# A change to a kernel

A Trainium2 kernel in raw Bass. Each change is traced through the code before it is run; then its result is given, and at the end why.

## The inputs

From the reference program:

~~~python
D_MODEL = 1024
BATCH = 1
SEQ = 256
DEPTH = 1
PLE_DIM = 256
GMLP_WIDTH = 1024
GMLP_GROUPS = 8
GMLP_CHUNK = 128
MOBA_HEADS = 8
MOBA_HEAD_DIM = 128
MOBA_WIDTH = MOBA_HEADS * MOBA_HEAD_DIM
MOBA_BLOCK = 256
MOBA_TOPK = 3
MOBA_QCHUNK = 32
REL_BUCKETS = 32
REL_MAX_DISTANCE = 1024
PEER_HEADS = 8
PEER_N_KEYS = 128
PEER_N_EXPERTS = PEER_N_KEYS * PEER_N_KEYS
PEER_TOPK = 16
PEER_KEY_DIM = 256
PEER_KEY_HALF = PEER_KEY_DIM // 2
PEER_TOK_CHUNK = 128
IN_WIDTHS = (GMLP_WIDTH, GMLP_WIDTH, MOBA_WIDTH, MOBA_WIDTH, MOBA_WIDTH, D_MODEL, D_MODEL)
IN_TOTAL = sum(IN_WIDTHS)
LN_EPS = 1e-5
NEG_INF = -1e30
_first_inputs = first_inputs
_narrow_inputs = first_inputs
DEPTH_2 = 2
N_MIXERS = 3
HEAD_DIM = 64
N_HEADS = D_MODEL // HEAD_DIM
D_FF = 4 * D_MODEL
ROPE_THETA = 10000.0
NORM_EPS = 1e-6
NEG_INF_2 = -1e30
NSA_KV_GROUPS = 4
NSA_CMP_LEN = 32
NSA_CMP_STRIDE = 16
NSA_CMP_HIDDEN = 4 * HEAD_DIM
NSA_SEL_LEN = 64
NSA_TOP_N = 16
NSA_WINDOW = 512
NSA_SEL_QBLOCK = 32
def setup_inputs(seed=0):
    out = dict(first_inputs(seed))
    for name, value in second_inputs(seed + 1).items():
        if name != "x":
            out[name + "_2"] = value
    for name, value in third_inputs(seed + 2).items():
        if name != "x":
            out[name + "_3"] = value
    return out
def setup_inputs(seed=0):
    import zlib
    import numpy as np
    out = dict(_drawn_inputs(seed))
    spreads = {}
    factors = {'norm_g_2': 8.0,
     'nsa_cmp_pos_2': 6.475,
     'fox_b_f_2': 3.433,
     'c_3': 3.462,
     'ada_w_3': 3.309,
     'ada_b_3': 8.0,
     'norm1_w_3': 8.0,
     'norm2_w_3': 8.0,
     'final_norm_w_3': 7.536,
     'm_w_in_3': 7.485,
     'm_i_bias_3': 24.396,
     'm_f_bias_3': 8.0,
     'm_conv_w_3': 8.0,
     'm_conv_b_3': 64.0,
     'm_norm_w_3': 8.0,
     'm_w_out_3': 7.55,
     'h_w_in_3': 6.355,
     'h_norm_w_3': 64.0,
     'h_w_out_3': 6.298,
     'ffn_w_gate_3': 6.019,
     'ffn_w_up_3': 5.619,
     'ffn_w_down_3': 5.657,
     'moe_router_3': 8.0,
     'moe_w_gate_3': 8.0,
     'moe_w_up_3': 7.524,
     'moe_w_down_3': 7.494}
    for name, (base, spread) in spreads.items():
        noise = np.random.default_rng([zlib.crc32(name.encode()), seed]).standard_normal(out[name].shape)
        drawn = base * np.exp(spread * noise) if base else spread * noise
        out[name] = jnp.asarray(drawn.astype(out[name].dtype))
    for name, factor in factors.items():
        out[name] = (out[name] * factor).astype(out[name].dtype)
    return out
~~~

## The kernel

This version passes the check below. Parts that the changes do not touch are left out, as marked.

~~~python
import math
from contextlib import ExitStack, contextmanager
import concourse.bass as bass
import numpy as np
from concourse import mybir
F32 = mybir.dt.float32
F32R = mybir.dt.float32r
BF16 = mybir.dt.bfloat16
U32 = mybir.dt.uint32
ALU = mybir.AluOpType
ACT = mybir.ActivationFunctionType
AX = mybir.AxisListType
P = 128
TOKENS = 256
TT = TOKENS // P
D = 1024
DK = D // P
CHUNK = 4096
RING = 4
WIDE = 512
NEG = -1e30
ALPHA = 2.0 ** 0.25
LN_EPS = 1e-5
RMS_EPS = 1e-6
# ... lines 25 to 144 left out
    bias = np.concatenate([toeplitz[:, :P, :P], toeplitz[:, P:, :]], 2).transpose(1, 0, 2).reshape(P, -1)
# ... lines 146 to 191 left out
    def __init__(self, eng, sem):
        self.eng, self.sem, self.n = eng, sem, 0
# ... lines 194 to 242 left out
    def wait(self, eng, c, turn=None):
# ... lines 244 to 252 left out
    def __init__(self, stream, kinds, hi, lo, high_ready, split, block_used):
        self.stream, self.hi, self.lo = stream, hi, lo
        self.high_ready, self.split, self.block_used = high_ready, split, block_used
        self.blocks = [(stream.taken + n, kind, q) for n, kind in enumerate(kinds) if kind != "." for q in range(4)]
        self.n_high = self.n_low = self.n_used = 0
# ... lines 258 to 283 left out
        c, _, q = self.blocks[b]
# ... lines 285 to 298 left out
def build(nc, d, widths, offsets):
    ctx = ExitStack()
    with ctx:
# ... lines 302 to 305 left out
        def sbuf(name, shape, dt=F32, mem=ctx):
            return mem.enter_context(buffer(name, shape, dt))
# ... lines 308 to 319 left out
        hT = sbuf("hT", [P, DK, TOKENS])
        n_cols = max(o + n for o, n in offsets["cols"].values())
        cols = sbuf("cols", [P, n_cols])
        ident = sbuf("ident", [P, P])
# ... lines 324 to 330 stand in the diff
        loaded = [ctx.enter_context(nc.semaphore(f"chunk_loaded_{i}")) for i in range(RING)]
# ... lines 332 to 338 left out
        def col(name, n=0, rows=P):
            o = offsets["cols"][name][0] + n
            return cols[0:rows, o:o + 1]
# ... lines 342 to 345 left out
        def product_t(pe, rhs, blocks, at, ready, freed, banks=4):
# ... lines 347 to 360 left out
        def product_n(pe, lhsT, at, ready, freed, tiles=TT, k_tiles=DK):
# ... lines 362 to 375 left out
        PARTS = ("high_ready", "split", "block_used")
# ... lines 377 to 386 left out
        def parts_t(pe, weights, x_parts, at, ready, freed, x_ready=None):
# ... lines 388 to 404 left out
        def parts_n(pe, weights, x_parts, at, ready, freed, x_ready=None):
# ... lines 406 to 424 left out
        def bank_n(at, n=WIDE):
            return ps[:, 4 + 2 * (at % 2):6 + 2 * (at % 2), 0:n]
        ALL_T = [(n * P, P) for n in range(4)]
        def keep_warm(pe, n, bank):
            columns = ones[:].bitcast(BF16)
            for _ in range(n):
                pe.matmul(ps[:, bank, :], columns[:, 0:P], columns, start=True, stop=True, skip_group_check=True)
        def transposes(pe, src, ready, freed, blocks=DK, banks=4, first=0):
            for b in range(blocks):
# ... lines 434 to 437 left out
                last.then_inc(ready, 1)
        stats = sbuf("stats", [P, TT, 2, 6])
# ... lines 440 to 450 stand in the diff
        def halves(ap):
            return ap.rearrange("p (c n) -> p c n", c=2)
# ... lines 453 to 485 stand in the diff
# ... lines 486 to 498 left out
            for t in range(TT):
                last = dve.scalar_tensor_tensor(out[:, t, :], y[:, t, :], rstd[:, t:t + 1], b, ALU.mult, ALU.add)
# ... lines 501 to 536 stand in the diff
                    else:
                        dve.wait_ge(self.act_hi, b // 2 + 1)
                        dve.tensor_tensor(self.parts[1][:, b, :], hT[:, b, :], self.parts[0][:, b, :],
                                          ALU.subtract).then_inc(self.ready, 1)
        with signals("x_loaded", "pool_step") as (x_loaded, pool_step), nc.Block() as block:
# ... lines 542 to 549 left out
            def _(pool):
# ... lines 551 to 556 stand in the diff
                pool.affine_select(out=ident[:], in_=ident[:], compare_op=ALU.not_equal, fill=1.0, base=0,
# ... lines 558 to 567 left out
        def mixers(mem):
# ... lines 569 to 581 left out
                def _(sp):
                    sp.dma_start(buf[:], d["mix"]).then_inc(params_loaded, 16)
                    stream.feed(sp, 10)
                    sp.dma_start(x[:], d["x"]).then_inc(x_loaded, 16)
                    sp.wait_ge(x_loaded, 16)
# ... lines 587 to 643 left out
                def _(sp):
                    sp.dma_start(buf_rel[:], d["rel"]).then_inc(rel_loaded, 16)
                    sp.wait_ge(rel_loaded, 16)
# ... lines 647 to 666 left out
                def _(pool):
                    for g in range(8):
                        pool.wait_ge(mixed_read, g + 1)
                        pool.tensor_tensor(uT[:, g, :], uT[:, g, :], gate[:, g % 2, :], ALU.mult).then_inc(gated, 1)
# ... lines 671 to 689 left out
            with signals("g_ready", "g_read", "t_ready", "t_read", "summed", "part_hi", "part_ready", "u_ready", *PARTS,
# ... lines 691 to 696 left out
                def _(sp):
                    stream.feed(sp, 8)
# ... lines 699 to 744 left out
                def _(pool):
                    for b in range(DK):
                        pool.wait_ge(t_read, DK + b + 1)
# ... lines 748 to 756 stand in the diff
                block = own.enter_context(nc.Block())
                @block.sync
                def _(sp):
                    sp.dma_start(buf_ln[:], d["ln1"]).then_inc(params_loaded, 16)
                    stream.feed(sp, 2)
# ... lines 762 to 771 left out
                def _(dve):
                    step = Chain(dve, dve_step)
                    weights.low(dve, 8)
                    for at in range(2):
                        dve.wait_ge(n_ready, at + 1)
                        for t in range(TT):
# ... lines 778 to 780 left out
                            if at == 1:
                                step(last)
                                dve.tensor_scalar(less_mean[:, t:t + 1], row_sum[:, t, 0:1], row_sum[:, t, 1:2], -1.0 / D,
                                                  ALU.add, ALU.mult).then_inc(mean_ready, 1)
# ... lines 785 to 798 stand in the diff
                act.wait_ge(turned, b + 1)
                act.activation(out[:, b, :], ps[:, b % 4, 0:TOKENS], ACT.Copy).then_inc(turned_read, 1)
        class HeadsT:
            SIGNALS = ("o_high_ready", "o_ready")
            def __init__(self, parts):
                self.parts = parts
            def begin(self, sems, mem):
                self.high_ready, self.ready = sems
            def turn(self, pe):
                pe.wait_ge(self.ready, 4)
            def high(self, act):
                for b in range(4):
                    act.activation(self.parts[0][:, 2 * b:2 * b + 2, :], ps[:, 4 + b, :].rearrange("p (k n) -> p k n", k=2),
                                   ACT.Copy).then_inc(self.high_ready, 1)
            def low(self, dve):
                for b in range(4):
                    dve.wait_ge(self.high_ready, b + 1)
                    o = slice(2 * b, 2 * b + 2)
                    dve.tensor_tensor(self.parts[1][:, o, :], ps[:, 4 + b, :].rearrange("p (k n) -> p k n", k=2),
                                      self.parts[0][:, o, :], ALU.subtract).then_inc(self.ready, 2)
            def operands(self, dve, weights):
# ... lines 820 to 827 stand in the diff
                    scored, scores_read, biased, exped, probs_ready, probs_turned, turned_copied, weighted, dve_step), \
                    ExitStack() as mem:
# ... lines 830 to 899 left out
        def feed_forward(kind, tiles, act_func, x_parts, gates=1, starts=True, stops=True, scale_by=None, work=None,
# ... lines 901 to 912 left out
            with signals("up_ready", "acted", "scaled_ready", "full_ready", "high_ready", "hidden_ready", "down_done",
# ... lines 914 to 1022 left out
                def _(act):
# ... lines 1024 to 1044 left out
                            split_down(j + 1, i)
# ... lines 1046 to 1056 stand in the diff
                        dve.wait_ge(up_hi_ready, later(j + 1, i))
                        dve.tensor_tensor(up_lo[:, j % 2, :], raw(j)[:, 0:n_up], up_hi[:, j % 2, :], ALU.subtract).then_inc(up_split, 1)
# ... lines 1059 to 1116 left out
                        step(j)
# ... lines 1118 to 1127 stand in the diff
# ... lines 1128 to 1161 left out
                    def _(sp):
                        sp.dma_start(buf[:], d["peer"]).then_inc(params_loaded, 16)
                        stream.feed(sp, 7)
# ... lines 1165 to 1233 left out
                    def _(act):
                        for n in range(TT * groups // 4):
                            act.wait_ge(scored, n + 1)
                            act.activation(score[:, n // 4, n % 4 * 4:n % 4 * 4 + 4, :],
                                           ps[:, n % 4, :].rearrange("p (b n) -> p b n", b=4), ACT.Copy).then_inc(score_read, 1)
                    @block.gpsimd
                    def _(pool):
                        pool.iota(key_no[:], pattern=[[1, KEYS]], base=0, channel_multiplier=0,
                                  allow_small_or_imprecise_dtypes=True)
# ... lines 1243 to 1258 left out
                    def _(sp):
                        stream.feed(sp, len(SEARCH_CHUNKS))
# ... lines 1261 to 1343 left out
            with ExitStack() as dense:
# ... lines 1345 to 1353 left out
# ... lines 1354 to 1361 stand in the diff
                def _(sp):
                    for g in range(ADA_ROWS // BIAS_ROWS):
                        sp.dma_start(mod[g * BAND + ADA_ROWS:(g + 1) * BAND, :],
                                     d["ada"][g * BIAS_ROWS:(g + 1) * BIAS_ROWS, :]).then_inc(bias_loaded, 16)
                    sp.wait_ge(bias_loaded, 16 * (ADA_ROWS // BIAS_ROWS))
                @block.tensor
                def _(pe):
                    keep_warm(pe, 40, 0)
                @block.vector
                def _(dve):
                    step = Chain(dve, dve_step)
                    for t in range(TT):
# ... lines 1374 to 1388 stand in the diff
# ... lines 1389 to 1414 left out
                def _(sp):
                    stream.feed(sp, len(SPREAD_CHUNKS))
# ... lines 1417 to 1507 left out
        def early_down(acted_of, gates, work):
            full = work[:, 1]
            first = stream.taken
            with signals("full_ready", "high_ready", "hidden_ready", "down_done", "down_hi_ready", "down_split") as (
# ... lines 1512 to 1518 left out
                def _(sp):
                    stream.feed(sp, EARLY // 4)
# ... lines 1521 to 1561 left out
                def _(pe):
# ... lines 1563 to 1585 left out
# ... lines 1586 to 1598 stand in the diff
                if beside is not None:
                    beside.begin(sems[len(PARTS):])
# ... lines 1601 to 1603 left out
                    def _(sp):
                        stream.feed(sp, 2)
# ... lines 1606 to 1620 left out
                def _(act):
# ... lines 1622 to 1644 stand in the diff
                        mixer.operands(dve, weights)
                        dve.wait_ge(n_ready, 1)
# ... lines 1647 to 1673 stand in the diff
            x_parts = token_parts(mem)
            with ExitStack() as mix:
# ... lines 1676 to 1688 left out
                with signals("params_loaded", "t_ready", "t_read", "n_ready", "n_read", "pool_step", "rot_made", "rotated", "with_sin",
# ... lines 1690 to 1695 left out
                    norm = PreNorm(lambda b: col("norm_g", b), x_parts, sems[len(PARTS):], own)
                    block = own.enter_context(nc.Block())
                    @block.sync
                    def _(sp):
                        sp.dma_start(buf[:], d["nsa"]).then_inc(params_loaded, 16)
                        stream.feed(sp, 6)
                        sp.wait_ge(params_loaded, 16)
                    @block.tensor
                    def _(pe):
# ... lines 1705 to 1714 left out
                        for c in range(4):
# ... lines 1716 to 1721 stand in the diff
# ... lines 1722 to 1737 left out
# ... lines 1738 to 1745 stand in the diff
# ... lines 1746 to 1755 left out
                    def _(dve):
# ... lines 1757 to 1783 left out
# ... lines 1784 to 1790 stand in the diff
# ... lines 1791 to 1827 left out
                    def _(sp):
                        stream.feed(sp, 2)
# ... lines 1830 to 1968 left out
                attention(16, scores, logits, lambda i, g, s: v_tok[:, s, of(i)[2], 2 * of(i)[0] + g, :], out,
                          lambda i, g: False, gate=gate)
                post_norm(p["post1"], mixer=HeadsT(x_parts))
            feed_forward("relu2", MLP_TILES, ACT.Relu, x_parts,
                         normalise=lambda *place: PreNorm(lambda b: col("norm_g", DK + b), x_parts, *place))
            post_norm(p["post2"])
        def fox(mem, buf_end):
            buf, p = params("fox", mem)
            x_parts = token_parts(mem)
            with ExitStack() as mix:
# ... lines 1979 to 1986 left out
                with signals("params_loaded", "t_ready", "t_read", "n_ready", "n_read", "act_step", "dve_step", "summed",
# ... lines 1988 to 1991 left out
                    norm = PreNorm(lambda b: col("norm_g", 2 * DK + b), x_parts, sems[len(PARTS):], own, xhat=v)
# ... lines 1993 to 1996 left out
                    def _(sp):
# ... lines 1998 to 2000 left out
                        sp.wait_ge(params_loaded, 32)
                    @block.tensor
# ... lines 2003 to 2008 stand in the diff
# ... lines 2009 to 2025 left out
# ... lines 2026 to 2033 stand in the diff
                                act.activation(forget[:, 0], ps[0:HEADS_B, 0, 0:TOKENS], ACT.Identity,
                                               bias=col("b_f", rows=HEADS_B)).then_inc(t_read, 1)
# ... lines 2036 to 2052 left out
                    def _(dve):
# ... lines 2054 to 2073 left out
                        for n in range(2):
                            dve.wait_ge(n_ready, n + 1)
# ... lines 2076 to 2082 stand in the diff
                        pool.affine_select(out=pick[:], in_=pick[:], compare_op=ALU.not_equal, fill=-1.0, base=0,
# ... lines 2084 to 2100 left out
                          lambda i, a: i % 2 == 0)
                biases.close()
                post_norm(p["post1"], mixer=HeadsT(x_parts))
# ... lines 2104 to 2113 stand in the diff
                    gated_y = mixer.squares
# ... lines 2115 to 2121 left out
                    def _(pe):
                        beside.select(pe)
                if mixer is not None:
                    @block.sync
                    def _(sp):
                        stream.feed(sp, 2)
# ... lines 2128 to 2135 left out
                def _(act):
                    if mixer is not None:
# ... lines 2138 to 2142 left out
                        for c in range(2):
# ... lines 2144 to 2155 stand in the diff
                        mixer.operands(dve, weights)
# ... lines 2157 to 2174 left out
                    def _(sp):
                        sp.dma_start(*ahead).then_inc(ahead_loaded, 16)
                        sp.wait_ge(ahead_loaded, 16)
        class GateRows:
            SIGNALS = ("repeated", "repeated_read")
            def __init__(self, layer, gates):
                self.rows = [layer * 12 + piece * 2 + half for piece in (2, 5) for half in range(2)]
                self.gates = [gate[:, half * WIDE:half * WIDE + WIDE] for gate in gates for half in range(2)]
# ... lines 2183 to 2196 left out
            def __init__(self, shifts, gates, gain):
                super().__init__(0, gates)
                self.shifts, self.gain = shifts, gain
# ... lines 2200 to 2226 left out
            def __init__(self, o, gate, first_w, parts):
                self.o, self.gate, self.first_w, self.parts = o, gate, first_w, parts
# ... lines 2229 to 2280 left out
        def mlstm(mem, x_parts, normalise):
# ... lines 2282 to 2290 left out
            with ExitStack() as conv, signals(
# ... lines 2292 to 2317 left out
                def _(sp):
                    stream.feed(sp, 7)
                @block.tensor
                def _(pe):
# ... lines 2322 to 2363 left out
                    for p in range(n_pairs):
# ... lines 2365 to 2369 left out
                        for h in (2 * p, 2 * p + 1):
                            pe.wait_ge(near_ready, h + 1)
                            pe.wait_ge(far_ready, h + 1)
                            for b in range(3):
                                last = pe.transpose(ps[:, 2 + h % 2, b * P:b * P + P], probs[h][:, b * P:b * P + P], ident[:])
                            last.then_inc(probs_turned, 1)
# ... lines 2376 to 2383 stand in the diff
                        if at in (4, 5):
                            act.activation(gate_t[:, at - 4], ps[lanes, at % 4, 0:TOKENS], ACT.Identity,
# ... lines 2386 to 2501 left out
# ... lines 2502 to 2508 stand in the diff
            return HeadNorm(v, out_gate, 0, x_parts)
        def hgrn2(mem, normalise):
# ... lines 2511 to 2538 left out
            with own, signals("t_ready", "t_read", "n_ready", "n_read", "g_copied", "act_step", "dve_step", "diff_ready", "exped",
# ... lines 2540 to 2548 left out
                def _(sp):
                    stream.feed(sp, 8)
                @block.tensor
                def _(pe):
# ... lines 2553 to 2556 left out
                    for n in range(4):
# ... lines 2558 to 2565 stand in the diff
# ... lines 2566 to 2588 left out
                def _(dve):
# ... lines 2590 to 2624 left out
# ... lines 2625 to 2631 stand in the diff
# ... lines 2632 to 2748 left out
        def mixture(normalise, scratch):
            with signals("logits_ready", "nat_ready", "nat_high", "nat_split", "shares_ready", "exped", "assigned_ready", "ranked",
# ... lines 2751 to 3068 left out
                def _(act):
# ... lines 3070 to 3116 left out
                    for g in range(tiles):
# ... lines 3118 to 3132 left out
                        if g + 1 < tiles:
# ... lines 3134 to 3139 stand in the diff
                    step = Chain(pool, pool_step)
                    pool.iota(number[:], pattern=[[1, EXPERTS]], base=0, channel_multiplier=0, allow_small_or_imprecise_dtypes=True)
                    pool.iota(position, pattern=[[1, P]], base=1, channel_multiplier=0, allow_small_or_imprecise_dtypes=True)
# ... lines 3143 to 3149 stand in the diff
                fox(own, buf_end)
# ... lines 3151 to 3172 left out
# ... lines 3173 to 3188 stand in the diff
                def _(sp):
                    for t in range(TT):
                        sp.wait_ge(normed, t + 1)
                        sp.dma_start(d["out"][:, t, :], x[:, t, :]).then_inc(stored, 16)
                    sp.wait_ge(stored, 16 * TT)
# ... lines 3194 to 3204 left out
    for section, parts in _param_layout(a).items():
# ... lines 3206 to 3224 left out
~~~

## The check

Each version is built for the chip and then run in the instruction-level simulator with its race detector on. The run must end, and the outputs must be finite and agree with the reference within bounds. A version can fail by a data race, a semaphore race, a deadlock, NaN or inf, wrong values, a read of memory that it has not written, or a refusal by the build. The simulator fills memory that was never written with NaN and refuses most reads of bytes that still belong to an earlier tile.

## Change 1, to the kernel above

~~~diff
--- before.py
+++ after.py
@@ -324,7 +324,8 @@
         ones = sbuf("ones", [P, TOKENS])
         mask = sbuf("mask", [P, TRI])
         eps_ln = sbuf("eps_ln", [P, 1])
-        minus_half = sbuf("minus_half", [P, 16])
+        eps_rms = sbuf("eps_rms", [P, 1])
+        minus_half = sbuf("minus_half", [P, TT])
         mod = sbuf("mod", [P, WIDE])
         band_row = sbuf("band_row", [P, BAND])
         ps = ctx.enter_context(nc.psum_tensor("ps", [P, 8, WIDE], F32))
@@ -440,11 +441,11 @@
         moments = sbuf("moments", [P, TT, 2])
         squares = sbuf("squares", [P, TT, 2])
         x_squares = sbuf("x_squares", [P, TT, 2])
-        x_square_parts = [1]
         row_sum = sbuf("row_sum", [P, TT, 2])
         less_mean = sbuf("less_mean", [P, TT])
         root_of_one = sbuf("root_of_one", [P, 1])
         spare = sbuf("spare", [P, TT])
+        x_root, y_root, first_half = moments[:, :, 0], moments[:, :, 1], spare
         rstd = sbuf("rstd", [P, TT])
         def y_banks(t):
             return ps[:, 4 + 2 * t:6 + 2 * t, :]
@@ -453,33 +454,33 @@
         def power(pool, var_ready, rstd_ready):
             pool.wait_ge(var_ready, 1)
             pool.tensor_tensor(rstd[:], spare[:], minus_half[:, 0:TT], ALU.pow).then_inc(rstd_ready, 1)
-        def token_powers(pool, var_ready, rstd_ready):
-            for t in range(TT):
-                pool.wait_ge(var_ready, t + 1)
-                pool.tensor_tensor(rstd[:, t:t + 1], spare[:, t:t + 1], minus_half[:, 0:1], ALU.pow).then_inc(rstd_ready, 1)
+        def warm_root(act):
+            act.activation(root_of_one[:], ones[:, 0:1], ACT.Sqrt)
+        def invert(dve, root, rooted, t, inverted):
+            dve.wait_ge(rooted, t + 1)
+            dve.reciprocal(rstd[:, t:t + 1], root[:, t:t + 1]).then_inc(inverted, 1)
+            dve.wait_ge(inverted, t + 1)
         def mean_square(act, out, of, to):
             return act.activation(out, of, ACT.Square, scale=D ** -0.5, accum_out=to)
-        def variance(dve, sums, t, parts):
-            if parts == 2:
-                return dve.tensor_scalar(spare[:, t:t + 1], sums[:, t, 0:1], sums[:, t, 1:2], RMS_EPS, ALU.add, ALU.add)
-            return dve.tensor_scalar(spare[:, t:t + 1], sums[:, t, 0:1], RMS_EPS, None, ALU.add)
-        def square_x(act, x_ready, junk, t):
+        def square_x(act, x_ready, junk, t, x_squared):
             act.wait_ge(x_ready, t + 1)
-            mean_square(act, junk[:, t, :], x[:, t, :], x_squares[:, t, 0:1])
-        def center(act, mean_ready, junk, squared):
+            mean_square(act, junk[:, t, :], x[:, t, :], x_squares[:, t, 0:1]).then_inc(x_squared, 1)
+            act.wait_ge(x_squared, t + 1)
+            act.activation(x_root[:, t:t + 1], x_squares[:, t, 0:1], ACT.Sqrt, bias=eps_rms[:])
+        def center(act, mean_ready, junk, squared, rooted):
             for t in range(TT):
                 act.wait_ge(mean_ready, t + 1)
                 act.activation(junk(t), halves(x[:, t, :]), ACT.Square, bias=less_mean[:, t:t + 1],
                                accum_out=squares[:, t, 0:1]).then_inc(squared, 1)
-        def norm_rows(dve, z, g, b, mean_ready, squared, var_ready, rstd_ready, weighed, normed):
+                act.wait_ge(squared, t + 1)
+                act.activation(y_root[:, t:t + 1], squares[:, t, 0:1], ACT.Sqrt, scale=1.0 / D, bias=eps_ln[:]).then_inc(rooted, 1)
+        def norm_rows(dve, z, g, b, mean_ready, rooted, inverted, weighed, normed):
             for t in range(TT):
                 dve.wait_ge(mean_ready, t + 1)
                 dve.scalar_tensor_tensor(z[:, t, :], x[:, t, :], less_mean[:, t:t + 1], g, ALU.add, ALU.mult).then_inc(weighed, 1)
-                dve.wait_ge(squared, t + 1)
-                dve.tensor_scalar(spare[:, t:t + 1], squares[:, t, 0:1], 1.0 / D, LN_EPS, ALU.mult, ALU.add).then_inc(var_ready, 1)
             for t in range(TT):
+                invert(dve, y_root, rooted, t, inverted)
                 dve.wait_ge(weighed, t + 1)
-                dve.wait_ge(rstd_ready, t + 1)
                 dve.scalar_tensor_tensor(x[:, t, :], z[:, t, :], rstd[:, t:t + 1], b, ALU.mult, ALU.add).then_inc(normed, 1)
         def layer_norm(dve, step, y, g, b, out, var_ready, rstd_ready, between=lambda n: None):
             for t in range(TT):
@@ -501,36 +502,44 @@
                 between(2 + t)
             return last
         class PreNorm:
-            SIGNALS = ("x_var_ready", "x_rstd_ready", "x_scaled", "x_turned", "x_turned_read", "x_act_hi",
-                       "x_part_hi", "x_part_ready")
+            SIGNALS = ("x_inverted", "x_scaled", "x_turned", "x_turned_read", "x_act_hi", "x_part_hi", "x_part_ready")
             def __init__(self, gain, x_parts, sems, mem, bias=None, xhat=None):
                 self.gain, self.bias, self.parts = gain, bias, x_parts
-                (self.var_ready, self.rstd_ready, self.scaled, self.turned, self.turned_read, self.act_hi,
-                 self.part_hi, self.ready) = sems
+                self.inverted, self.scaled, self.turned, self.turned_read, self.act_hi, self.part_hi, self.ready = sems
                 self.xhat = sbuf("xhat", [P, TT, D], mem=mem) if xhat is None else xhat
+            def turned_block(self, b):
+                return ps[:, 4 + b // 2, b % 2 * TOKENS:b % 2 * TOKENS + TOKENS]
             def scale(self, dve):
+                dve.reciprocal(rstd[:], x_root[:]).then_inc(self.inverted, 1)
+                dve.wait_ge(self.inverted, 1)
                 for t in range(TT):
-                    variance(dve, x_squares, t, x_square_parts[0]).then_inc(self.var_ready, 1)
+                    dve.tensor_scalar(self.xhat[:, t, :], x[:, t, :], rstd[:, t:t + 1], None, ALU.mult).then_inc(self.scaled, 1)
+            def turn(self, pe):
+                keep_warm(pe, 7, 0)
                 for t in range(TT):
-                    dve.wait_ge(self.rstd_ready, t + 1)
-                    dve.tensor_scalar(self.xhat[:, t, :], x[:, t, :], rstd[:, t:t + 1], None, ALU.mult).then_inc(self.scaled, 1)
-            def power(self, pool):
-                token_powers(pool, self.var_ready, self.rstd_ready)
-            def turn(self, pe):
-                keep_warm(pe, 11, 0)
-                pe.wait_ge(self.scaled, TT)
-                transposes(pe, self.xhat, self.turned, self.turned_read, first=4)
+                    pe.wait_ge(self.scaled, t + 1)
+                    for b in range(DK):
+                        last = pe.transpose(self.turned_block(b)[:, t * P:t * P + P], self.xhat[:, t, b * P:b * P + P], ident[:])
+                        if t == TT - 1:
+                            last.then_inc(self.turned, 1)
+            def whole(self, act, b):
+                bias = 0.0 if self.bias is None else self.bias(b)
+                act.activation(hT[:, b, :], self.turned_block(b), ACT.Identity, scale=self.gain(b), bias=bias).then_inc(self.turned_read, 1)
             def columns(self, act):
                 for b in range(DK):
                     act.wait_ge(self.turned, b + 1)
-                    bias = 0.0 if self.bias is None else self.bias(b)
-                    if b % 2 == 0 and self.parts is not None:
-                        act.activation(self.parts[0][:, b, :], ps[:, 4 + b % 4, 0:TOKENS], ACT.Identity, scale=self.gain(b),
-                                       bias=bias).then_inc(self.act_hi, 1)
-                    act.activation(hT[:, b, :], ps[:, 4 + b % 4, 0:TOKENS], ACT.Identity, scale=self.gain(b),
-                                   bias=bias).then_inc(self.turned_read, 1)
+                    if self.parts is not None and (self.bias is None or b % 2 == 0):
+                        act.activation(self.parts[0][:, b, :], self.turned_block(b), ACT.Identity, scale=self.gain(b),
+                                       bias=0.0 if self.bias is None else self.bias(b)).then_inc(self.act_hi, 1)
+                    if self.bias is not None:
+                        self.whole(act, b)
             def split(self, dve):
                 for b in range(DK):
+                    if self.bias is None:
+                        dve.wait_ge(self.act_hi, b + 1)
+                        dve.scalar_tensor_tensor(self.parts[1][:, b, :], self.turned_block(b), self.gain(b), self.parts[0][:, b, :],
+                                                 ALU.mult, ALU.subtract).then_inc(self.ready, 1)
+                        continue
                     dve.wait_ge(self.turned_read, b + 1)
                     if b % 2:
                         split_block(dve, hT, self.parts, b, self.part_hi, self.ready, b // 2)
@@ -551,6 +560,8 @@
                 step = Chain(pool, pool_step)
                 pool.memset(ones[:], 1.0)
                 pool.memset(minus_half[:], -0.5)
+                pool.memset(eps_ln[:], LN_EPS)
+                pool.memset(eps_rms[:], RMS_EPS)
                 pool.memset(mask[:], 0.0)
                 pool.memset(band_row[:], 0.0)
                 step(pool.memset(ident[:], 0.0))
@@ -748,9 +759,9 @@
                         pool.tensor_tensor(mT[:, b, :], mT[:, b, :], part_b[:, b, :], ALU.add).then_inc(summed, 1)
             projections.close()
             buf_ln, p = params("ln1", mem)
-            with signals("params_loaded", "n_ready", "n_read", "mean_ready", "squared", "var_ready", "rstd_ready", "dve_step",
+            with signals("params_loaded", "n_ready", "n_read", "mean_ready", "squared", "rooted", "inverted", "dve_step",
                          "weighed", "normed", "turned", "turned_read", *PARTS) as (
-                    params_loaded, n_ready, n_read, mean_ready, squared, var_ready, rstd_ready, dve_step,
+                    params_loaded, n_ready, n_read, mean_ready, squared, rooted, inverted, dve_step,
                     weighed, normed, turned, turned_read, *sems), ExitStack() as own:
                 weights = weight_parts("nn", sems, own)
                 z = hT[:].rearrange("p k n -> p (k n)").rearrange("p (t n) -> p t n", t=TT)
@@ -785,14 +796,13 @@
                             elif t == TT - 1:
                                 last.then_inc(n_read, 1)
                     dve.wait_ge(params_loaded, 16)
-                    norm_rows(dve, z, p["g"], p["b"], mean_ready, squared, var_ready, rstd_ready, weighed, normed)
-                @block.gpsimd
-                def _(pool):
-                    token_powers(pool, var_ready, rstd_ready)
+                    norm_rows(dve, z, p["g"], p["b"], mean_ready, rooted, inverted, weighed, normed)
                 @block.scalar
                 def _(act):
+                    weights.high(act, 4)
+                    warm_root(act)
                     weights.high(act, 8)
-                    center(act, mean_ready, lambda t: ps[:, 2 * t:2 * t + 2, :], squared)
+                    center(act, mean_ready, lambda t: ps[:, 2 * t:2 * t + 2, :], squared, rooted)
                     copy_turned(act, hT, turned, turned_read)
         def copy_turned(act, out, turned, turned_read):
             for b in range(DK):
@@ -820,8 +830,6 @@
                 weights.low(dve, 1)
                 self.low(dve)
                 weights.low(dve, 8)
-            def power(self, pool):
-                pass
         def attention(n, scores, logits, values, out, fresh, gate=None):
             with signals("scored", "scores_read", "biased", "exped", "probs_ready", "probs_turned", "turned_copied", "weighted",
                          "dve_step") as (
@@ -1046,11 +1054,13 @@
                     split_up(0)
                     if norm is not None:
                         norm.columns(act)
+                        act.activation(root_of_one[:], ones[:, 0:1], act_func)
                     split_up(1)
                     split_down(0)
                     run(act, step, tiles - 2)
                     for j in range(tiles - 2, tiles):
                         step(j)
+                    warm_root(act)
                 @block.vector
                 def _(dve):
                     def split_up(j, i=None):
@@ -1118,10 +1128,6 @@
                     if rows is not None:
                         dve.wait_ge(rows_summed, (len(LATE_ROWS) + 3) // 4)
                         dve.tensor_tensor(mod[:], mod[:], ps[:, 2, :], ALU.add)
-                if norm is not None:
-                    @block.gpsimd
-                    def _(pool):
-                        norm.power(pool)
         def peer(mem):
             expert = sbuf("expert", [P, 3, TOKENS], mem=mem)
             key_no = sbuf("key_no", [P, KEYS], mem=mem)
@@ -1354,8 +1360,8 @@
                 row_sums = sbuf("row_sums", [P, 4, WIDE], mem=dense)
                 feed_forward("peer", KEYS - EARLY, ACT.Gelu, x_parts, scale_by=gates, starts=False, work=work, ahead=(buf_2[:], d["ln2"]),
                              rows=(lambda k: cond_at[:, k, BAND - 1:BAND], one_at, row_sums))
-            with signals("bias_loaded", "mean_ready", "squared", "var_ready", "rstd_ready", "weighed", "normed", "dve_step") as (
-                    bias_loaded, mean_ready, squared, var_ready, rstd_ready, weighed, normed, dve_step), \
+            with signals("bias_loaded", "mean_ready", "squared", "rooted", "inverted", "weighed", "normed", "x_squared", "dve_step") as (
+                    bias_loaded, mean_ready, squared, rooted, inverted, weighed, normed, x_squared, dve_step), \
                     buffer("junk", [P, TT, D]) as junk, nc.Block() as block:
                 z = hT[:].rearrange("p k n -> p (k n)").rearrange("p (t n) -> p t n", t=TT)
                 @block.sync
@@ -1374,15 +1380,12 @@
                         o = halves(x[:, t, :])
                         step(dve.scalar_tensor_tensor(o, o, 1.0, y_banks(t), ALU.mult, ALU.add, accum_out=row_sum[:, t, 0:1]))
                         dve.tensor_scalar(less_mean[:, t:t + 1], row_sum[:, t, 0:1], -1.0 / D, None, ALU.mult).then_inc(mean_ready, 1)
-                    norm_rows(dve, z, p["g"], p["b"], mean_ready, squared, var_ready, rstd_ready, weighed, normed)
+                    norm_rows(dve, z, p["g"], p["b"], mean_ready, rooted, inverted, weighed, normed)
                 @block.scalar
                 def _(act):
-                    center(act, mean_ready, lambda t: halves(junk[:, t, :]), squared)
+                    center(act, mean_ready, lambda t: halves(junk[:, t, :]), squared, rooted)
                     for t in range(TT):
-                        square_x(act, normed, junk, t)
-                @block.gpsimd
-                def _(pool):
-                    token_powers(pool, var_ready, rstd_ready)
+                        square_x(act, normed, junk, t, x_squared)
         def load_gates(act, gates, slot, group):
             src = kept_gates.rearrange("b p (g n) -> b p g n", n=GROUP * SPAN)
             src = src[:, :, group, :] if type(group) is int else src[:, :, bass.ds(group, 1), :].rearrange("b p a n -> b p (a n)")
@@ -1586,13 +1589,12 @@
                     stream.taken += EARLY // 4
                     stream.pending = False
         def post_norm(g, mixer=None, beside=None):
-            with signals("n_ready", "n_read", "squared", "var_ready", "rstd_ready", "y_weighed", "x_ready", *PARTS,
+            with signals("n_ready", "n_read", "squared", "rooted", "inverted", "y_weighed", "x_ready", "x_squared", *PARTS,
                          *(mixer.SIGNALS if mixer else ()), *(beside.SIGNALS if beside else ())) as (
-                    n_ready, n_read, squared, var_ready, rstd_ready, y_weighed, x_ready, *sems), ExitStack() as own:
-                square_parts, first_weighed = (1, 0) if mixer is None else (2, 1)
+                    n_ready, n_read, squared, rooted, inverted, y_weighed, x_ready, x_squared, *sems), ExitStack() as own:
+                first_weighed = 0 if mixer is None else 1
                 weighed_y = sbuf("weighed_y", [P, TT, D], mem=own)
                 junk = sbuf("junk", [P, TT, D], mem=own)
-                x_square_parts[0] = 1
                 if mixer is not None:
                     weights = weight_parts("nn", sems[:len(PARTS)], own)
                     mixer.begin(sems[len(PARTS):], own)
@@ -1622,23 +1624,31 @@
                     if mixer is not None:
                         weights.high(act, 2)
                         mixer.high(act)
+                        weights.high(act, 4)
+                        warm_root(act)
                         weights.high(act, 8)
                         act.wait_ge(y_weighed, 1)
                         for t in range(TT):
-                            mean_square(act, junk[:, t, 0:WIDE], bank_n(0)[:, t, :], squares[:, t, 0:1])
+                            mean_square(act, junk[:, t, 0:WIDE], bank_n(0)[:, t, :], squares[:, t, 0:1]).then_inc(squared, 1)
+                        act.wait_ge(squared, TT)
+                        act.activation(first_half[:], squares[:, :, 0], ACT.Identity, bias=eps_rms[:]).then_inc(squared, 1)
                         act.wait_ge(n_ready, 2)
                     for t in range(TT):
                         if t == 1:
                             act.wait_ge(y_weighed, first_weighed + 1)
                         if mixer is not None:
-                            last = mean_square(act, junk[:, t, WIDE:], bank_n(1)[:, t, :], squares[:, t, 1:2])
+                            mean_square(act, junk[:, t, WIDE:], bank_n(1)[:, t, :], squares[:, t, 1:2]).then_inc(squared, 1)
+                            act.wait_ge(squared, TT + 2 + t)
+                            last = act.activation(y_root[:, t:t + 1], squares[:, t, 1:2], ACT.Sqrt, bias=first_half[:, t:t + 1])
                         else:
-                            last = mean_square(act, halves(junk[:, t, :]), y_banks(t), squares[:, t, 0:1])
-                        last.then_inc(squared, 1)
+                            mean_square(act, halves(junk[:, t, :]), y_banks(t), squares[:, t, 0:1]).then_inc(squared, 1)
+                            act.wait_ge(squared, t + 1)
+                            last = act.activation(y_root[:, t:t + 1], squares[:, t, 0:1], ACT.Sqrt, bias=eps_rms[:])
+                        last.then_inc(rooted, 1)
                     for t in range(TT):
                         if beside is not None:
                             beside.keep(act, t)
-                        square_x(act, x_ready, junk, t)
+                        square_x(act, x_ready, junk, t, x_squared)
                 @block.vector
                 def _(dve):
                     if mixer is not None:
@@ -1647,27 +1657,19 @@
                         dve.tensor_tensor(weighed_y[:, :, 0:WIDE], bank_n(0), spread(g[:, 0:WIDE], 1, TT), ALU.mult).then_inc(y_weighed, 1)
                         dve.wait_ge(n_ready, 2)
                     for t in (1, 0):
-                        if t == 0:
-                            dve.wait_ge(squared, 1)
-                            variance(dve, squares, 0, square_parts).then_inc(var_ready, 1)
                         if mixer is not None:
                             last = dve.tensor_tensor(weighed_y[:, t, WIDE:], bank_n(1)[:, t, :], g[:, WIDE:], ALU.mult)
                         else:
                             last = dve.tensor_tensor(halves(weighed_y[:, t, :]), y_banks(t), halves(g), ALU.mult)
                         last.then_inc(y_weighed, 1)
-                    dve.wait_ge(squared, 2)
-                    variance(dve, squares, 1, square_parts).then_inc(var_ready, 1)
                     dve.wait_ge(y_weighed, first_weighed + TT)
                     for t in range(TT):
-                        dve.wait_ge(rstd_ready, t + 1)
+                        invert(dve, y_root, rooted, t, inverted)
                         dve.scalar_tensor_tensor(x[:, t, :], weighed_y[:, t, :], rstd[:, t:t + 1], x[:, t, :], ALU.mult,
                                                  ALU.add).then_inc(x_ready, 1)
-                @block.gpsimd
-                def _(pool):
-                    if mixer is not None:
-                        mixer.power(pool)
-                    token_powers(pool, var_ready, rstd_ready)
-                    if beside is not None:
+                if beside is not None:
+                    @block.gpsimd
+                    def _(pool):
                         beside.gains(pool)
         def nsa(mem):
             buf, p = params("nsa", mem)
@@ -1716,6 +1718,7 @@
                             at = parts_t(pe, weights, x_parts, at, t_ready, t_read, norm.ready if at == 0 else None)
                             if c == 1:
                                 pe.wait_ge(rot_made, 1)
+                                pe.wait_ge(norm.turned_read, DK)
                             if c >= 1:
                                 rotate(2 * c - 2)
                                 rotate(2 * c - 1)
@@ -1738,8 +1741,11 @@
                         product_n(pe, hT, 1, n_ready, n_read)
                     @block.scalar
                     def _(act):
+                        weights.high(act, 2)
+                        norm.columns(act)
                         weights.high(act, 4)
-                        norm.columns(act)
+                        for b in range(DK):
+                            norm.whole(act, b)
                         for at in range(16):
                             weights.high(act, at + 4)
                             out = qk[:, at, :] if at < n_rope else v_cmp_t[:, at - n_rope, :]
@@ -1784,7 +1790,6 @@
                         dve.tensor_copy(branch[:].rearrange("p t h a -> p t (h a)"), bank_n(1, 48))
                     @block.gpsimd
                     def _(pool):
-                        norm.power(pool)
                         step = Chain(pool, pool_step)
                         pool.memset(rot[:], 0.0)
                         pool.memset(shift[:], 0.0)
@@ -2003,6 +2008,7 @@
                     def _(pe):
                         norm.turn(pe)
                         at = parts_t(pe, weights, x_parts, 0, t_ready, t_read, norm.ready)
+                        pe.wait_ge(norm.turned_read, DK)
                         at = product_t(pe, hT, [(0, HEADS_B)], at, t_ready, t_read)
                         for _ in range(3):
                             at = parts_t(pe, weights, x_parts, at, t_ready, t_read)
@@ -2026,8 +2032,11 @@
                         parts_n(pe, weights, x_parts, 1, n_ready, n_read)
                     @block.scalar
                     def _(act):
+                        weights.high(act, 2)
+                        norm.columns(act)
                         weights.high(act, 4)
-                        norm.columns(act)
+                        for b in range(DK):
+                            norm.whole(act, b)
                         for at in range(n_t):
                             act.wait_ge(t_ready, at + 1)
                             if at == 4:
@@ -2076,7 +2085,6 @@
                             dve.tensor_copy(v[:, :, n * WIDE:n * WIDE + WIDE], bank_n(n)).then_inc(n_read, 1)
                     @block.gpsimd
                     def _(pool):
-                        norm.power(pool)
                         step = Chain(pool, pool_step)
                         pool.wait_ge(norm.ready, DK)
                         step(pool.memset(pick[:], 0.0))
@@ -2104,10 +2112,9 @@
             feed_forward("relu2", MLP_TILES, ACT.Relu, x_parts,
                          normalise=lambda *place: PreNorm(lambda b: col("norm_g", 3 * DK + b), x_parts, *place))
         def add_gated(gate, mixer=None, beside=None, ahead=None):
-            with signals("n_ready", "n_read", "y_gated", "x_ready", "ahead_loaded", *PARTS, *(mixer.SIGNALS if mixer else ()),
+            with signals("n_ready", "n_read", "y_gated", "x_ready", "x_squared", "ahead_loaded", *PARTS, *(mixer.SIGNALS if mixer else ()),
                          *(beside.SIGNALS if beside else ())) as (
-                    n_ready, n_read, y_gated, x_ready, ahead_loaded, *sems), ExitStack() as own:
-                x_square_parts[0] = 1 if mixer is None else 2
+                    n_ready, n_read, y_gated, x_ready, x_squared, ahead_loaded, *sems), ExitStack() as own:
                 if mixer is not None:
                     weights = weight_parts("nn", sems[:len(PARTS)], own)
                     mixer.begin(sems[len(PARTS):], own)
@@ -2144,12 +2151,18 @@
                             o = slice(c * WIDE, c * WIDE + WIDE)
                             for t in range(TT):
                                 act.wait_ge(x_ready, 1 if c == 0 else 2 + t)
-                                mean_square(act, gated_y[:, t, o], x[:, t, o], x_squares[:, t, c:c + 1])
+                                mean_square(act, gated_y[:, t, o], x[:, t, o], x_squares[:, t, c:c + 1]).then_inc(x_squared, 1)
+                                if c == 1:
+                                    act.wait_ge(x_squared, TT + 2 + t)
+                                    act.activation(x_root[:, t:t + 1], x_squares[:, t, 1:2], ACT.Sqrt, bias=first_half[:, t:t + 1])
+                            if c == 0:
+                                act.wait_ge(x_squared, TT)
+                                act.activation(first_half[:], x_squares[:, :, 0], ACT.Identity, bias=eps_rms[:]).then_inc(x_squared, 1)
                         return
                     for t in range(TT):
                         if beside is not None:
                             beside.keep(act, t)
-                        square_x(act, x_ready, gated_y, t)
+                        square_x(act, x_ready, gated_y, t, x_squared)
                 @block.vector
                 def _(dve):
                     if mixer is not None:
@@ -2376,8 +2389,9 @@
                     values(n_pairs - 1)
                 @block.scalar
                 def _(act):
+                    weights.high(act, 2)
+                    norm.columns(act)
                     weights.high(act, 4)
-                    norm.columns(act)
                     act.wait_ge(pad_ready, 1)
                     for at in range(DK + 2):
                         act.wait_ge(t_ready, at + 1)
@@ -2502,7 +2516,6 @@
                 @block.gpsimd
                 def _(pool):
                     step = Chain(pool, pool_step)
-                    norm.power(pool)
                     step(pool.memset(pick[:], 0.0))
                     pool.affine_select(out=pick[:], in_=pick[:], compare_op=ALU.not_equal, fill=1.0, base=0,
                                        pattern=[[-1, HEADS_C], [0, P]], channel_multiplier=1).then_inc(pick_ready, 1)
@@ -2558,8 +2571,9 @@
                         parts_n(pe, weights, x_parts, n, n_ready, n_read)
                 @block.scalar
                 def _(act):
+                    weights.high(act, 2)
+                    norm.columns(act)
                     weights.high(act, 4)
-                    norm.columns(act)
                     for at in range(16):
                         out, func = (qT, ACT.Silu) if at < 8 else (log_f, ACT.Copy)
                         weights.high(act, at + 4)
@@ -2625,7 +2639,6 @@
                     keep(3)
                 @block.gpsimd
                 def _(pool):
-                    norm.power(pool)
                     pool.memset(k_dec[0][:, :, P:TOKENS], 0.0)
                     pool.memset(q_dec[0][:, :, 0:P], 0.0)
             with ExitStack() as att:
@@ -3134,6 +3147,7 @@
                             silu(g + 1)
                         if g + 3 < tiles:
                             up_high_of(g + 3, 1)
+                    warm_root(act)
                     slot_y_high(SLOTS - 1)
                 @block.gpsimd
                 def _(pool):
@@ -3143,7 +3157,6 @@
                     step(pool.memset(sooner, 1.0))
                     pool.affine_select(out=sooner, in_=sooner, compare_op=ALU.is_ge, fill=0.0, base=-1,
                                        pattern=[[1, P]], channel_multiplier=-1).then_inc(tables_ready, 1)
-                    norm.power(pool)
         def second_and_third(mem):
             buf_end, p_end = params("end", mem)
             with ExitStack() as own:
@@ -3173,16 +3186,12 @@
             mixture(lambda *place: norm(3, None, *place), buf_end)
             buf_last, p_last = params("last", mem)
             add_gated(gate(3), ahead=(buf_last[:], d["last"]))
-            with signals("var_ready", "rstd_ready", "normed", "stored") as (var_ready, rstd_ready, normed, stored), nc.Block() as block:
-                @block.gpsimd
-                def _(pool):
-                    token_powers(pool, var_ready, rstd_ready)
+            with signals("inverted", "normed", "stored") as (inverted, normed, stored), nc.Block() as block:
                 @block.vector
                 def _(dve):
+                    dve.reciprocal(rstd[:], x_root[:]).then_inc(inverted, 1)
+                    dve.wait_ge(inverted, 1)
                     for t in range(TT):
-                        variance(dve, x_squares, t, x_square_parts[0]).then_inc(var_ready, 1)
-                    for t in range(TT):
-                        dve.wait_ge(rstd_ready, t + 1)
                         dve.scalar_tensor_tensor(x[:, t, :], x[:, t, :], rstd[:, t:t + 1], p_last["norm_w"], ALU.mult,
                                                  ALU.mult).then_inc(normed, 1)
                 @block.sync
~~~

### Trace

1. The hunks, in order.
- `minus_half` shrinks to `[P, TT]`. `eps_rms` is new, and `eps_ln` and `eps_rms` get memsets.
- `x_root`, `y_root` are columns 0 and 1 of `moments`; `first_half` is `spare`.
- `token_powers` and `variance` go. `warm_root` and `invert` come; `square_x`, `center` and `norm_rows` take roots from ACT and reciprocals on DVE.
- `PreNorm` has seven signals. `turned_block(b)` lies in bank `4 + b // 2`, half `b % 2`. With `bias is None`, DVE splits directly from PSUM.
- The ln1 block and the block after peer use `rooted` and `inverted`.
- `HeadsT.power` goes. `feed_forward` gains table warmers and loses its pool block.
- `post_norm` has new `squared` counts and loses the DVE wait before `t == 0`.
- nsa and fox wait on `norm.turned_read` and run `whole` later. mlstm and hgrn2 reorder `weights.high`.
- `add_gated` builds `first_half` and `x_root`. The mixture and the last block lose the pool power.

2. Are the new constants written before use? `pool.memset(eps_ln[:], LN_EPS)` and the one for `eps_rms` sit in the opening block beside `ones`. Their first readers, `center` and `square_x`, are in later blocks, and the opening memsets are Pool's with only SBUF outputs. All printed uses of `minus_half` index at most `0:TT`; the code of `HeadNorm` is left out, so a wider use cannot be judged.

3. Arithmetic of the layer norm: `y_root = sqrt(squares / D + eps_ln)`, the same variance plus epsilon as before. `invert` waits `rooted >= t + 1`, writes `rstd[:, t]`, increments `inverted` to t+1 and waits for it. The scalar read of `rstd` is therefore ordered, which matters because the Trainium skill's VectorE page says the drain does not make a same-engine read-after-write safe.

4. Counts in `post_norm` with a mixer. The two first-half squares bring `squared` to 2, ACT waits `TT` = 2, and `first_half` makes it 3. At t = 0 the second-half square makes 4, and the wait is `TT + 2 + 0` = 4. At t = 1 it is 5 against 5. Without a mixer: 1 against 1, then 2 against 2. Every increment comes from one in-order engine, so no value can be met by a different one.

5. Counts in `add_gated`, c loop. At c = 0 there are two squares, a wait for 2, then `first_half` at 3. At c = 1 they reach 4 and 5 against waits 4 and 5. The value is mean of half one, plus `RMS_EPS`, plus mean of half two, under the root. These agree with the former `variance`.

6. Does `x_root` survive until it is read? It is written at the end of one block, and `PreNorm.scale` or the last block reads it in a later one, exactly where `x_squares` used to cross. `y_root` is the other column of `moments`. `reciprocal(rstd[:], x_root[:])` has a two-element strided input and matching shape `[P, TT]`.

7. Order on ACT in nsa: `weights.high(act, 2)`, `columns`, `weights.high(act, 4)`, then `whole`. `columns` waits for `turned`, which needs PE, which needs `scaled` from DVE. If DVE ran a low split of four weight blocks before `scale`, this would be a cycle. Those DVE lines are left out, so no deadlock can be claimed. PE's later use of `hT` is held by `pe.wait_ge(norm.turned_read, DK)`, and `whole` needs nothing from PE beyond `turned`.

8. The new DVE split is `scalar_tensor_tensor` with in0 = `turned_block(b)` in PSUM, a `[P, 1]` gain, and in1 = `parts[0]` in SBUF. Only one tensor input is in PSUM, so the operand rule is met. `act_hi` b+1 orders the read of `parts[0][:, b]`.

9. Now the banks of `turned_block`. Block 0 is bank 4 columns 0–255; block 1 is bank 4 columns 256–511; blocks 6 and 7 share bank 7. `turn` with t = 0 writes all eight left halves with no increment. With t = 1 it writes b = 0 into bank 4 columns 128–255 and increments `turned` to 1, then at once writes b = 1 into bank 4 columns 384–511. Meanwhile ACT passes `act.wait_ge(self.turned, b + 1)` for b = 0 and reads bank 4 columns 0–255. Is anything ordering that read against the PE write of block 1? PE waits only on `scaled`, already at 2. No line does. Formerly block 0 was in bank 4 and block 1 in bank 5.

10. The bytes are disjoint, so does it count? The Trainium skill's PSUM page says a TensorE write and a ScalarE read on one bank and quadrant collide even at disjoint columns, and that PSUM must be guarded by bank. Both accesses span all 128 partitions, so every quadrant is shared. The middle trip b = 4, 5 in bank 6 and the last trip b = 6, 7 in bank 7 repeat it.

11. Same layout between ACT and DVE, with `bias is None`: after `act_hi` = 1, DVE reads block 0 in bank 4, while ACT, once `turned` is 2, reads block 1 in bank 4. ACT never waits for DVE here. `whole` later rereads banks 4–7, again without waiting for `self.ready`.

12. `post_norm`, the removed `dve.wait_ge(squared, 1)`. DVE reads t = 1, then t = 0. ACT reads t = 0, waits `y_weighed`, then reads t = 1. Bank pair t = 1 is still guarded. Pair t = 0 (banks 4 and 5 without a mixer, bank 6 with one) had its guard in the removed wait; now ACT's `mean_square` and DVE's weighing of it are unordered. The surviving `y_weighed` wait orders two reads only, so it exists for the bank.

13. Are banks 4–7 free before later accumulation? In relu2, PE consumes parts after `norm.ready`, whose eight increments follow the DVE reads and thus ACT's high reads. That place closes.

14. Weighing. Counts, values and initial writes close on the printed lines. What stays open is bank ordering: the shared banks of `turned_block`, first met in the `PreNorm` of nsa, and before it the `post_norm`-style read pairs if one runs earlier. The PE write against ACT read of step 9 is the sharpest, since PE goes on to the neighbour right after its increment. Whether the detector works by bank or by bytes decides the result; the bank conflict is the likeliest first failure.

Verdict before the run: it fails with a data race (chance of passing: 40 in 100).

### Result

The version failed with a data race.

~~~text
PsumBankConflict: PSUM bank conflict (core 0): Activation READ(ps) and the earlier PE WRITE(ps) both use PSUM bank 4, partitions 0-31, and nothing orders them: the earlier instruction is PE instruction #6563 and engine Activation is only synchronized with PE instructions through #6562.
Prior Instruction I-12368 :  PE Matmult out=[dt.float32@ps_set+2432:[[4096, 128], [1, 128]]] in=[dt.float32@ident_set:[[128, 128], [1, 128]], dt.float32@xhat_set+1152:[[2048, 128], [1, 128]]] start_tensor_calc=True stop_tensor_calc=True is_transpose=True tile_size=(128, 128) tile_position=(0, 0)  update:S[x_turned_14]++1
Current Instruction I-12917 : ACT Activation wait:S[x_turned_14]>=1 out=[dt.float32r@x_both_5_set:[[4096, 128], [1, 256]]] in=[dt.float32@ps_set+2048:[[4096, 128], [1, 256]], 0, dt.float32@cols_set+40:[[203, 128], [1, 1]], 0] func=ActivationFunctionType.Identity  update:S[x_act_hi_14]++1
~~~

## Trying a fix

Step 9 found it: PE #6563 at `ps_set+2432` is block 1's write in bank 4, while `x_turned_14` >= 1 covers only #6562 before ACT's read at `ps_set+2048`. The repair must order `turned_block` by whole banks, also closing the read pairs of steps 11 and 12.

~~~diff
--- before.py
+++ after.py
@@ -524,9 +524,11 @@
                             last.then_inc(self.turned, 1)
             def whole(self, act, b):
+                if self.bias is None:
+                    act.wait_ge(self.ready, b // 2 * 2 + 2)
                 bias = 0.0 if self.bias is None else self.bias(b)
                 act.activation(hT[:, b, :], self.turned_block(b), ACT.Identity, scale=self.gain(b), bias=bias).then_inc(self.turned_read, 1)
             def columns(self, act):
                 for b in range(DK):
-                    act.wait_ge(self.turned, b + 1)
+                    act.wait_ge(self.turned, b // 2 * 2 + 2)
                     if self.parts is not None and (self.bias is None or b % 2 == 0):
                         act.activation(self.parts[0][:, b, :], self.turned_block(b), ACT.Identity, scale=self.gain(b),
@@ -537,5 +539,5 @@
                 for b in range(DK):
                     if self.bias is None:
-                        dve.wait_ge(self.act_hi, b + 1)
+                        dve.wait_ge(self.act_hi, b // 2 * 2 + 2)
                         dve.scalar_tensor_tensor(self.parts[1][:, b, :], self.turned_block(b), self.gain(b), self.parts[0][:, b, :],
                                                  ALU.mult, ALU.subtract).then_inc(self.ready, 1)
@@ -1658,4 +1660,6 @@
                         dve.wait_ge(n_ready, 2)
                     for t in (1, 0):
+                        if t == 0:
+                            dve.wait_ge(squared, 1 if mixer is None else TT + 2)
                         if mixer is not None:
                             last = dve.tensor_tensor(weighed_y[:, t, WIDE:], bank_n(1)[:, t, :], g[:, WIDE:], ALU.mult)
~~~

Each bank now passes from PE to ACT after both its blocks, then to DVE, then back to ACT for `whole`. The counts 2, 4, 6, 8 are all reached; in `post_norm` `squared` reaches 1 or 4 before ACT needs DVE's second weighing. The risk is a cycle through left-out DVE lines before `split`, or another bank conflict in left-out code of later blocks. Both seem less likely than a pass. Chance of passing: 77 in 100.

The patched version passed the check.

The run confirms the bank-wise order; the patched version was not run on a chip. The patch cures the fault, but the run did not test the `split`, `whole` and `post_norm` waits alone. It gives up the overlap of neighbouring blocks within a bank and restores a wait the change removed. The forecast's path "then to DVE, then back to ACT for `whole`" does not hold for every `PreNorm`: with a bias, `split` reads `hT` in SBUF and `whole` runs inside `columns`, so DVE does not read the bank there.

## Why change 1 failed

The deciding rule, on the Trainium skill's PSUM page, is that two engines must be ordered per bank and quadrant, not per byte. Before the change, `ps[:, 4 + b % 4, 0:TOKENS]` put adjacent blocks in different banks.

A chip is exposed too: the skill page measured a TensorE write against a ScalarE read of one bank and quadrant raising `PSUM_COLLISION`, even at disjoint columns; colliding readers mostly get wrong data. This kernel on a chip: not run.

The trace in hindsight. The verdict before the run was right. Steps 9 and 10 decided it, and both hold.

The message settles step 14's doubt: the detector judges by bank, since the bytes are disjoint.

The message reports neither step 12's unguarded t = 0 bank pair in `post_norm` nor step 11's ACT and DVE reads of one bank. The patched version orders both, so its pass does not show whether the detector would have reported them.

Step 13 rests on feed-forward PE lines left out. Step 7 rightly left its deadlock question open; the patched version ran to the end with ACT's order unchanged and more waits added.

To carry over. When a PSUM layout is repacked so that two blocks share a bank, check that accesses of different engines to one bank and quadrant are ordered, two reads included; in particular, check whether a producer's write after a per-block increment lands in the bank that the increment just released to a reader on another engine.
